# Encoder block with attention, bidirectional gated recurrence and a gated FFN

A Trainium2 kernel in Tile, and a series of changes to it. Each change is traced through the code, then its result is given.

The kernel normalises 1024 tokens and 16 meta tokens, keeps their transposes as hi/lo pairs in eight `X` pages, and forms every projection on PE as three matmuls per term, in `mm3` or inline in `ga_steps`. Phase one writes q to `q_d`, keeps `kT` and `vt` in SBUF, and loops over eight channel blocks whose gated recurrence, scanned in both directions on VectorE, goes to `rm_d`. Phase two runs eight heads of eight query tiles: scores in two PSUM tiles `SB`, softmax on VectorE and Activation, a DMA transpose into `PT`, and a delayed `emit_pv` that adds the gated attention to the recurrent part and, for heads 0 to 6, writes `mix_d`. Phase three applies `w_out`, the second norm and 22 FFN slices accumulated in `hres`. The framework orders all of this from the accesses in the code and from slot counts, with 16 shared `pg` pages and eight PSUM banks in each phase.

## The inputs

The reference program's inputs, by name, type and shape:

~~~text
x: float32 [1, 1024, 1024]
meta_tokens: float32 [16, 1024]
norm1_g: float32 [1, 1024]
w_in: float32 [1, 1024, 5632]
conv_w: float32 [1, 4, 1024]
conv_b: float32 [1, 1024]
rg_wa: float32 [1, 2, 8, 128, 128]
rg_ba: float32 [1, 2, 1024]
rg_wx: float32 [1, 2, 8, 128, 128]
rg_bx: float32 [1, 2, 1024]
rg_lambda: float32 [1, 2, 1024]
q_norm_g: float32 [1, 128]
k_norm_g: float32 [1, 128]
w_out: float32 [1, 1024, 1024]
norm2_g: float32 [1, 1024]
w_ffn_in: float32 [1, 1024, 5632]
w_ffn_out: float32 [1, 2816, 1024]
~~~

## The kernel

This version passes the check below.

~~~python
import math
from contextlib import ExitStack
import concourse.bass as bass
import concourse.tile as tile
from concourse import mybir
from concourse._compat import with_exitstack
F32 = mybir.dt.float32
F32R = mybir.dt.float32r
F16 = mybir.dt.float16
BF16 = mybir.dt.bfloat16
AF = mybir.ActivationFunctionType
ALU = mybir.AluOpType
AX = mybir.AxisListType
ENG = mybir.EngineType
PSUM = bass.MemoryType.PSUM
D = 1024
T = 1024
NM = 16
NK = T + NM
HD = 128
NH = 8
NKV = 2
NB = 8
DFF = 2816
NF = DFF // 128
EPS = 1e-6
C0 = NM + 512
PG = 4 * C0
KPAD = 1152
COL_Q, COL_K, COL_XR, COL_GR, COL_GA, COL_GM = 0, 1024, 1536, 2560, 3584, 4608
N_PAGES = 16
@with_exitstack
def tile_hybrid_encoder_block(
    ctx: ExitStack,
    tc: tile.TileContext,
    x: bass.AP,
    meta_tokens: bass.AP,
    norm1_g: bass.AP,
    w_in: bass.AP,
    conv_w: bass.AP,
    conv_b: bass.AP,
    rg_wa: bass.AP,
    rg_ba: bass.AP,
    rg_wx: bass.AP,
    rg_bx: bass.AP,
    rg_lambda: bass.AP,
    q_norm_g: bass.AP,
    k_norm_g: bass.AP,
    w_out: bass.AP,
    norm2_g: bass.AP,
    w_ffn_in: bass.AP,
    w_ffn_out: bass.AP,
    ident_in: bass.AP,
    cos_in: bass.AP,
    sin_in: bass.AP,
    out: bass.AP,
):
    nc = tc.nc
    V, S, G, PE, SP = nc.vector, nc.scalar, nc.gpsimd, nc.tensor, nc.sync
    x = x[0]
    out = out[0]
    w_in = w_in[0]
    w_out = w_out[0]
    w_ffn_in = w_ffn_in[0]
    w_ffn_out = w_ffn_out[0]
    dram = ctx.enter_context(tc.tile_pool(name="dram", bufs=1, space=bass.MemoryType.DRAM))
    const = ctx.enter_context(tc.tile_pool(name="const", bufs=1))
    pages = ctx.enter_context(tc.tile_pool(name="pages", bufs=N_PAGES))
    small = ctx.enter_context(tc.tile_pool(name="small", bufs=4))
    def page(shape, dtype, name):
        return pages.tile(shape, dtype, tag="pg", name=name)
    def f32(ap):
        return ap.bitcast(F32)
    def split(src, hi, lo):
        S.activation(out=hi, in_=src, func=AF.Copy)
        V.tensor_tensor(out=lo, in0=src, in1=f32(hi), op=ALU.subtract)
    def mm3(ps, terms):
        n = len(terms)
        for k, (lh, ll, rh, rl) in enumerate(terms):
            PE.matmul(out=ps, lhsT=lh, rhs=rh, start=(k == 0), stop=False)
            PE.matmul(out=ps, lhsT=lh, rhs=rl, start=False, stop=False)
            PE.matmul(out=ps, lhsT=ll, rhs=rh, start=False, stop=(k == n - 1))
    ident = const.tile([128, 128], F32, name="ident")
    SP.dma_start(out=ident, in_=ident_in)
    q_d = [dram.tile([2, HD, T], F32, name=f"q_d{h}") for h in range(NH)]
    rm_d = [dram.tile([128, T], F32, name=f"rm_d{b}") for b in range(NB)]
    mix_d = [dram.tile([128, T], F32, name=f"mix_d{h}") for h in range(NH - 1)]
    def rstd(sq_sum, n, count, scale=1.0):
        k = sq_sum.shape[1]
        v, sd, r, e = (small.tile([128, 4], F32, name=nm)[:n, :k] for nm in ("rv", "sd", "r", "re"))
        V.tensor_scalar(out=v, in0=sq_sum, scalar1=1.0 / count, scalar2=EPS, op0=ALU.mult, op1=ALU.add)
        S.activation(out=sd, in_=v, func=AF.Sqrt)
        V.reciprocal(out=r, in_=sd)
        V.tensor_tensor(out=e, in0=r, in1=r, op=ALU.mult)
        V.tensor_tensor(out=e, in0=e, in1=v, op=ALU.mult)
        V.tensor_scalar(out=e, in0=e, scalar1=-0.5 * scale, scalar2=1.5 * scale, op0=ALU.mult, op1=ALU.add)
        V.tensor_tensor(out=r, in0=r, in1=e, op=ALU.mult)
        return r
    def norm_rows(rows, n, gain, y):
        ss = small.tile([128, 1], F32, name="ss")
        S.activation(out=y, in_=rows, func=AF.Square, accum_out=ss[:n])
        r = rstd(ss[:n], n, D)
        V.scalar_tensor_tensor(out=y, in0=rows, scalar=r, in1=gain[:n], op0=ALU.mult, op1=ALU.mult)
    def real(c):
        return NM if c == 0 else 0
    kv_pool = tc.tile_pool(name="kv", bufs=1)
    kvp = kv_pool.__enter__()
    kT = kvp.tile([128, 2, NKV, NK], F32R, name="kT")
    vt = kvp.tile([128, 9, 2, NKV * HD], F16, name="vt")
    undo = kvp.tile([128, 1], F32, name="undo")
    X = [[[None, None], [None, None]], [[None, None], [None, None]]]
    for hl in range(2):
        for kh in range(2):
            X[hl][kh][0] = page([128, 4, C0], F32R, f"xn{hl}{kh}0")
            X[hl][kh][1] = page([128, 4, 512], F32R, f"xn{hl}{kh}1")
    def xs(hl, kk, c, a, b):
        return X[hl][kk // 4][c][:, kk % 4, a:b]
    psp = tc.tile_pool(name="ps1", bufs=1, space=PSUM)
    ps1 = psp.__enter__()
    def psA(name):
        return ps1.tile([128, 2, 512], F32, tag="A", bufs=3, name=name)
    def psB(name):
        return ps1.tile([128, 512], F32, tag="B", bufs=2, name=name)
    p1a_pool = tc.tile_pool(name="p1a", bufs=2)
    pa = p1a_pool.__enter__()
    g1b = pa.tile([128, D], F32, bufs=1, name="g1b")
    qgb = pa.tile([128, HD], F32, bufs=1, name="qgb")
    kgb = pa.tile([128, HD], F32, bufs=1, name="kgb")
    cosT = pa.tile([128, 8, HD], F32, bufs=1, name="cosT")
    sinT = pa.tile([128, 8, HD], F32, bufs=1, name="sinT")
    vm = pa.tile([128, NKV * HD], F32, bufs=1, name="vm")
    xt = {}
    def load_x(t):
        if t == "m":
            p = pa.tile([128, D], F32, bufs=1, name="xm")
            SP.dma_start(out=p[:NM], in_=meta_tokens)
            xt[t] = p[:NM]
        else:
            if t % 2 == 0:
                p = page([128, 2, D], F32, "xp")
                xt[t], xt[t + 1] = p[:, 0], p[:, 1]
            SP.dma_start(out=xt[t], in_=x[128 * t:128 * t + 128])
    def load_group(col):
        gp = []
        for j in range(2):
            raw = page([128, 4, 512], F32, "wraw")
            SP.dma_start(out=raw, in_=w_in[512 * j:512 * j + 512, col:col + 512].rearrange("(k p) c -> p k c", p=128))
            for i in range(2):
                w = page([128, 2, 2, 512], F32R, "wgrp")
                split(raw[:, 2 * i:2 * i + 2], w[:, :, 0], w[:, :, 1])
                gp.append(w)
        return gp
    def emit_norm(t):
        n, c, o = (NM, 0, 0) if t == "m" else (128, t // 4, real(t // 4) + 128 * (t % 4))
        rows = xt.pop(t)
        y = pa.tile([128, D], F32, name="y")
        norm_rows(rows, n, g1b, y[:n])
        ps = psA("xT")
        for kk in range(8):
            PE.transpose(out=ps[:, kk // 4, n * (kk % 4):n * (kk % 4) + n], in_=y[:n, 128 * kk:128 * kk + 128], identity=ident[:n, :n])
        for kh in range(2):
            src = ps[:, kh, 0:4 * n].rearrange("p (k t) -> p k t", k=4)
            split(src, X[0][kh][c][:, :, o:o + n], X[1][kh][c][:, :, o:o + n])
    def nat_project(ps, w, c, o):
        mm3(ps, [(xs(0, kk, c, o, o + 128), xs(1, kk, c, o, o + 128), w[kk // 2][:, kk % 2, 0], w[kk // 2][:, kk % 2, 1]) for kk in range(8)])
    def swap_terms(dst, src, sn, nh):
        s4 = src.rearrange("p h (a f i) -> p h a f i", a=2, f=2)
        d4 = dst.rearrange("p h (a f i) -> p h a f i", a=2, f=2)
        n4 = sn.rearrange("p (a f i) -> p a f i", a=2, f=2)
        for f in range(2):
            V.tensor_tensor(
                out=d4[:, :, :, f], in0=s4[:, :, :, 1 - f],
                in1=n4[:, :, f].unsqueeze(1).to_broadcast([128, nh, 2, 32]), op=ALU.mult,
            )
    def head_norm_rope(ps, n, nh, gain, t, scale):
        src = ps.rearrange("p (h d) -> p h d", h=nh)
        sq = pa.tile([128, 4, HD], F32, name="sq")
        S.activation(out=sq[:n, :nh], in_=src, func=AF.Square)
        ss = small.tile([128, 4], F32, name="hs")
        V.tensor_reduce(out=ss[:n, :nh], in_=sq[:n, :nh], axis=AX.X, op=ALU.add)
        r = rstd(ss[:n, :nh], n, HD, scale)
        qn = pa.tile([128, 4, HD], F32, name="qn")
        for h in range(nh):
            V.scalar_tensor_tensor(out=qn[:n, h], in0=src[:, h], scalar=r[:, h:h + 1], in1=gain[:n], op0=ALU.mult, op1=ALU.mult)
        if t == "m":
            return qn
        qs = pa.tile([128, 4, HD], F32, name="qs")
        swap_terms(qs[:, :nh], qn[:, :nh], sinT[:, t], nh)
        V.tensor_tensor(out=qn[:, :nh], in0=qn[:, :nh], in1=cosT[:, t].unsqueeze(1).to_broadcast([128, nh, HD]), op=ALU.mult)
        V.tensor_tensor(out=qn[:, :nh], in0=qn[:, :nh], in1=qs[:, :nh], op=ALU.add)
        return qn
    def emit_kv(t, w):
        c, o, n = (0, 0, NM) if t == "m" else (t // 4, real(t // 4) + 128 * (t % 4), 128)
        ps = psB("kvps")
        nat_project(ps, w, c, o)
        if t == "m":
            S.activation(out=vm[:NM], in_=ps[:NM, 256:512], func=AF.Copy)
        else:
            S.activation(out=vf[:, t], in_=ps[:, 256:512], func=AF.Copy)
        return head_norm_rope(ps[:n, 0:256], n, NKV, kgb, t, 1.0)
    def emit_kT(t, kn):
        n, o = (NM, T) if t == "m" else (128, 128 * t)
        ps = psA("kTps")
        for h in range(NKV):
            PE.transpose(out=ps[:, 0, n * h:n * h + n], in_=kn[:n, h], identity=ident[:n, :n])
        split(ps[:, 0, 0:NKV * n].rearrange("p (h t) -> p h t", h=NKV), kT[:, 0, :, o:o + n], kT[:, 1, :, o:o + n])
    def emit_q(t, w):
        ps = psB("qps")
        nat_project(ps, w, t // 4, real(t // 4) + 128 * (t % 4))
        return head_norm_rope(ps, 128, 4, qgb, t, HD ** -0.5)
    def emit_qT(t, g, qn):
        ps = psA("qTps")
        for h in range(4):
            PE.transpose(out=ps[:, 0, 128 * h:128 * h + 128], in_=qn[:, h], identity=ident)
        st = pa.tile([128, 2, 4, 128], F32R, name="qst")
        split(ps[:, 0].rearrange("p (h t) -> p h t", h=4), st[:, 0], st[:, 1])
        for h in range(4):
            SP.dma_start(out=q_d[4 * g + h][:, :, 128 * t:128 * t + 128].rearrange("l d t -> d l t"), in_=f32(st[:, :, h]))
    load_x(0)
    SP.dma_start(out=g1b, in_=norm1_g.to_broadcast([128, D]))
    wkv = load_group(COL_K)
    load_x("m")
    load_x(1)
    SP.dma_start(out=kgb, in_=k_norm_g.to_broadcast([128, HD]))
    SP.dma_start(out=cosT, in_=cos_in)
    SP.dma_start(out=sinT, in_=sin_in)
    SP.dma_start(out=qgb, in_=q_norm_g.to_broadcast([128, HD]))
    vf = page([128, 8, NKV * HD], F32, "vf")
    emit_norm(0)
    emit_norm("m")
    emit_norm(1)
    prev = None
    for t in range(8):
        if t + 2 < 8:
            load_x(t + 2)
            emit_norm(t + 2)
        cur = emit_kv(t, wkv)
        if prev is not None:
            emit_kT(*prev)
        prev = (t, cur)
    cur = emit_kv("m", wkv)
    emit_kT(*prev)
    prev = ("m", cur)
    rows = pa.tile([88, 128], F32, bufs=1, name="rows")
    SP.dma_start(out=rows[0:16], in_=rg_ba[0].rearrange("r (b c) -> (r b) c", c=128))
    SP.dma_start(out=rows[16:32], in_=rg_bx[0].rearrange("r (b c) -> (r b) c", c=128))
    SP.dma_start(out=rows[32:48], in_=rg_lambda[0].rearrange("r (b c) -> (r b) c", c=128))
    SP.dma_start(out=rows[48:80], in_=conv_w[0].rearrange("j (b c) -> (j b) c", c=128))
    SP.dma_start(out=rows[80:88], in_=conv_b.rearrange("o (b c) -> (o b) c", c=128))
    cst = const.tile([128, 88], F32, name="cst")
    cL = const.tile([128, 16], F32, name="cL")
    ncL = const.tile([128, 16], F32, name="ncL")
    def emit_consts():
        ps = psB("cps")
        PE.transpose(out=ps[:, 0:88], in_=rows, identity=ident[:88, :88])
        V.tensor_copy(out=cst, in_=ps[:, 0:88])
        lam = cst[:, 32:48]
        ng = const.tile([128, 16], F32, name="ng")
        z = const.tile([128, 16], F32, name="z")
        w = const.tile([128, 16], F32, name="lw")
        w2 = const.tile([128, 16], F32, name="lw2")
        acc = const.tile([128, 16], F32, name="lacc")
        V.tensor_scalar(out=ng, in0=lam, scalar1=-1.0, scalar2=None, op0=ALU.mult)
        V.tensor_tensor(out=z, in0=lam, in1=ng, op=ALU.min)
        S.activation(out=z, in_=z, func=AF.Exp)
        V.tensor_scalar(out=w, in0=z, scalar1=2.0, scalar2=None, op0=ALU.add)
        V.reciprocal(out=w, in_=w)
        V.tensor_tensor(out=w, in0=w, in1=z, op=ALU.mult)
        V.tensor_tensor(out=w2, in0=w, in1=w, op=ALU.mult)
        V.tensor_scalar(out=acc, in0=w2, scalar1=1.0 / 17, scalar2=1.0 / 15, op0=ALU.mult, op1=ALU.add)
        for k in (13, 11, 9, 7, 5, 3, 1):
            V.tensor_tensor(out=acc, in0=acc, in1=w2, op=ALU.mult)
            V.tensor_scalar(out=acc, in0=acc, scalar1=1.0 / k, scalar2=None, op0=ALU.add)
        V.tensor_tensor(out=acc, in0=acc, in1=w, op=ALU.mult)
        V.tensor_scalar(out=ng, in0=ng, scalar1=0.0, scalar2=None, op0=ALU.max)
        V.scalar_tensor_tensor(out=acc, in0=acc, scalar=2.0, in1=ng, op0=ALU.mult, op1=ALU.add)
        V.tensor_scalar(out=cL, in0=acc, scalar1=8.0, scalar2=None, op0=ALU.mult)
        V.tensor_scalar(out=ncL, in0=acc, scalar1=-8.0, scalar2=None, op0=ALU.mult)
    def emit_v():
        mx = small.tile([128, 2], F32, bufs=1, name="mx")
        V.memset(mx, 0.0)
        V.tensor_reduce(out=mx[:, 0:1], in_=vf, axis=AX.XY, op=ALU.max, apply_absolute_value=True)
        V.tensor_reduce(out=mx[:NM, 1:2], in_=vm[:NM], axis=AX.X, op=ALU.max, apply_absolute_value=True)
        m1 = small.tile([128, 1], F32, bufs=1, name="m1")
        V.tensor_tensor(out=m1, in0=mx[:, 0:1], in1=mx[:, 1:2], op=ALU.max)
        ma = small.tile([128, 1], F32, bufs=1, name="ma")
        G.partition_all_reduce(ma, m1, 128, bass.bass_isa.ReduceOp.absmax)
        V.tensor_scalar(out=ma, in0=ma, scalar1=1e-30, scalar2=None, op0=ALU.max)
        V.tensor_scalar(out=undo, in0=ma, scalar1=2.0 ** -28, scalar2=None, op0=ALU.mult)
        V.tensor_scalar(out=m1, in0=ma, scalar1=2.0 ** -14, scalar2=None, op0=ALU.mult)
        vsc = small.tile([128, 1], F32, bufs=1, name="vsc")
        V.reciprocal(out=vsc, in_=m1)
        V.memset(vt[:, 8], 0.0)
        for dst, src, n in ((vt[:, 0:8], vf, 128), (vt[:NM, 8:9], vm[:NM].unsqueeze(1), NM)):
            S.activation(out=dst[:, :, 0], in_=src, func=AF.Copy, scale=vsc[:n])
            V.scalar_tensor_tensor(out=dst[:, :, 1], in0=src, scalar=vsc[:n], in1=dst[:, :, 0], op0=ALU.mult, op1=ALU.subtract)
    for g in range(2):
        wq = load_group(COL_Q + 512 * g)
        for t in range(8):
            cur = emit_q(t, wq)
            if len(prev) == 2:
                emit_kT(*prev)
            else:
                emit_qT(*prev)
            prev = (t, g, cur)
        if g == 0:
            emit_v()
    emit_consts()
    emit_qT(*prev)
    p1a_pool.__exit__(None, None, None)
    p1b_pool = tc.tile_pool(name="p1b", bufs=1, reuse_waits="tile")
    pb = p1b_pool.__enter__()
    def load_block(col, pool, bufs):
        raw = pool.tile([128, 8, 128], F32, tag="raw", bufs=bufs, name="raw")
        SP.dma_start(out=raw, in_=w_in[:, col:col + 128].rearrange("(k p) c -> p k c", p=128))
        w = page([128, 2, 8, 128], F32R, "wblk")
        split(raw, w[:, 0], w[:, 1])
        return w
    def feat_project(ps, w, c, a, b):
        mm3(ps, [(w[:, 0, kk], w[:, 1, kk], xs(0, kk, c, a, b), xs(1, kk, c, a, b)) for kk in range(8)])
    def project_real(ps, w):
        feat_project(ps[:, 0], w, 0, NM, C0)
        feat_project(ps[:, 1], w, 1, 0, 512)
    H0 = C0 // 2
    def load_gates(b):
        raw = pb.tile([128, 2, 2, 128], F32, name="graw")
        SP.dma_start(out=raw[:, :, 0], in_=rg_wa[0][:, b].rearrange("r c d -> c r d"))
        SP.dma_start(out=raw[:, :, 1], in_=rg_wx[0][:, b].rearrange("r c d -> c r d"))
        w = pb.tile([128, 2, 2, 2, 128], F32R, name="gw")
        split(raw, w[:, 0], w[:, 1])
        return w
    def halves(ap):
        return ap[:, 0:C0].rearrange("p (j t) -> p j t", j=2)
    def rnn_a(b):
        w = load_block(COL_XR + 128 * b, pb, 3)
        gw = load_gates(b)
        pA, pB = psA("xrA"), psB("xrB")
        feat_project(pA[:, 0, 0:H0], w, 0, 0, H0)
        feat_project(pA[:, 1, 0:H0], w, 0, H0, C0)
        feat_project(pB, w, 1, 0, 512)
        xp = pb.tile([128, NK + 3], F32, name="xrp")
        G.memset(xp[:, 0:2], 0.0)
        G.memset(xp[:, NK + 2:NK + 3], 0.0)
        S.activation(out=halves(xp[:, 2:]), in_=pA[:, :, 0:H0], func=AF.Copy)
        S.activation(out=xp[:, 2 + C0:2 + NK], in_=pB, func=AF.Copy)
        xc = pb.tile([128, NK], F32, bufs=2, name="xc")
        S.activation(out=xc, in_=xp[:, 0:NK], func=AF.Identity, scale=cst[:, 48 + b:49 + b], bias=cst[:, 80 + b:81 + b])
        for j in range(1, 4):
            V.scalar_tensor_tensor(
                out=xc, in0=xp[:, j:j + NK], scalar=cst[:, 48 + 8 * j + b:49 + 8 * j + b], in1=xc, op0=ALU.mult, op1=ALU.add,
            )
        xh = page([128, 2, NK], F32R, "xch")
        split(xc, xh[:, 0], xh[:, 1])
        return gw, xc, xh
    def rnn_gelu(b):
        w = load_block(COL_GM + 128 * b, pb, 3)
        pm = psA("gmA")
        project_real(pm, w)
        sg = pb.tile([128, T], F32, name="sg")
        S.activation(out=sg, in_=pm.rearrange("p j t -> p (j t)"), func=AF.Sigmoid)
        w = load_block(COL_GR + 128 * b, pb, 3)
        ps = psA("grA")
        project_real(ps, w)
        flat = ps.rearrange("p j t -> p (j t)")
        tg = pb.tile([128, T], F32, name="tg")
        S.activation(out=tg, in_=flat, func=AF.Square)
        V.tensor_scalar(out=tg, in0=tg, scalar1=0.044715, scalar2=1.0, op0=ALU.mult, op1=ALU.add)
        V.tensor_tensor(out=tg, in0=tg, in1=flat, op=ALU.mult)
        S.activation(out=tg, in_=tg, func=AF.Tanh, scale=math.sqrt(2.0 / math.pi))
        V.scalar_tensor_tensor(out=tg, in0=tg, scalar=1.0, in1=flat, op0=ALU.add, op1=ALU.mult)
        V.scalar_tensor_tensor(out=tg, in0=tg, scalar=0.5, in1=sg, op0=ALU.mult, op1=ALU.mult)
        return tg
    def rnn_b(b, gw, xc, xh, tg):
        ri, aa = [], []
        for r in range(2):
            p = page([128, 2, NK], F32, "ri")
            ri.append(p)
            for kind in range(2):
                wh, wl = gw[:, 0, r, kind], gw[:, 1, r, kind]
                bias = cst[:, 16 * kind + 8 * r + b:16 * kind + 8 * r + b + 1]
                def gate(ps, a, e):
                    mm3(ps, [(wh, wl, xh[:, 0, a:e], xh[:, 1, a:e])])
                pA = psA("gA")
                if r == 0:
                    pB = psB("gB")
                    gate(pA[:, 0, 0:H0], 0, H0)
                    gate(pA[:, 1, 0:H0], H0, C0)
                    gate(pB, C0, NK)
                    S.activation(out=halves(p[:, kind]), in_=pA[:, :, 0:H0], func=AF.Sigmoid, bias=bias)
                    S.activation(out=p[:, kind, C0:NK], in_=pB, func=AF.Sigmoid, bias=bias)
                else:
                    gate(pA[:, 0], NM, C0)
                    gate(pA[:, 1], C0, NK)
                    S.activation(out=p[:, kind, NM:NK], in_=pA.rearrange("p j t -> p (j t)"), func=AF.Sigmoid, bias=bias)
        for r in range(2):
            p = ri[r]
            lo = 0 if r == 0 else NM
            q = page([128, 2, NK], F32, "aa")
            aa.append(q)
            rr, ii = p[:, 0, lo:NK], p[:, 1, lo:NK]
            a1, a2 = q[:, 0, lo:NK], q[:, 1, lo:NK]
            cc = slice(8 * r + b, 8 * r + b + 1)
            S.activation(out=a1, in_=rr, func=AF.Exp, scale=ncL[:, cc])
            S.activation(out=a2, in_=a1, func=AF.Square)
            S.activation(out=rr, in_=rr, func=AF.Tanh, scale=cL[:, cc])
            V.scalar_tensor_tensor(out=rr, in0=a2, scalar=1.0, in1=rr, op0=ALU.add, op1=ALU.mult)
            V.tensor_tensor(out=ii, in0=ii, in1=xc[:, lo:NK], op=ALU.mult)
        for r in range(2):
            lo = 0 if r == 0 else NM
            rr = ri[r][:, 0, lo:NK]
            S.activation(out=rr, in_=rr, func=AF.Sqrt)
        for r in range(2):
            p, q = ri[r], aa[r]
            lo = 0 if r == 0 else NM
            rr, ii, a1 = p[:, 0, lo:NK], p[:, 1, lo:NK], q[:, 0, lo:NK]
            V.tensor_tensor(out=ii, in0=ii, in1=rr, op=ALU.mult)
            if r:
                rr, ii, a1 = rr[:, ::-1], ii[:, ::-1], a1[:, ::-1]
            V.tensor_tensor_scan(out=rr, data0=a1, data1=ii, initial=0.0, op0=ALU.mult, op1=ALU.add)
        hf, hb = ri[0][:, 0, NM:NK], ri[1][:, 0, NM:NK]
        V.tensor_tensor(out=hf, in0=hf, in1=hb, op=ALU.add)
        V.tensor_tensor(out=hf, in0=hf, in1=tg, op=ALU.mult)
        SP.dma_start(out=rm_d[b], in_=hf)
    for b in range(NB):
        st = rnn_a(b)
        tg = rnn_gelu(b)
        rnn_b(b, *st, tg)
    wga = load_block(COL_GA, pb, 3)
    def load_head(h):
        q = page([128, 2, T], F32R, "qh")
        G.dma_start(out=q, in_=q_d[h].rearrange("l d t -> d l t"))
        return q
    ga0 = page([128, 2, T], F32, "gar")
    ps = psA("ga0")
    project_real(ps, wga)
    S.activation(out=ga0[:, 0], in_=ps.rearrange("p j t -> p (j t)"), func=AF.Copy)
    SP.dma_start(out=ga0[:, 1], in_=rm_d[0])
    p1b_pool.__exit__(None, None, None)
    psp.__exit__(None, None, None)
    p2_pool = tc.tile_pool(name="p2", bufs=2, reuse_waits="tile")
    p2 = p2_pool.__enter__()
    psp = tc.tile_pool(name="ps2", bufs=1, space=PSUM, reuse_waits="tile")
    ps2 = psp.__enter__()
    SB = [ps2.tile([128, 3, 512], F32, name=f"S{i}") for i in range(2)]
    KC = 348
    for s in SB:
        V.memset(s[:, 2, NK - 2 * KC:KC], -1e30)
    PP = [p2.tile([128, 2, KPAD], F16, bufs=1, name=f"PP{i}") for i in range(3)]
    for p in PP:
        G.memset(p[:, :, NK:KPAD], 0.0)
    n_tile = [0]
    PT = {}
    def emit_scores(h, i, q):
        kv = h // 4
        n = n_tile[0]
        n_tile[0] += 1
        s = SB[n % 2]
        pair = PP[n % 3]
        for j in range(3):
            a, e = KC * j, min(KC * j + KC, NK)
            qs = slice(128 * i, 128 * i + 128)
            mm3(s[:, j, 0:e - a], [(q[:, 0, qs], q[:, 1, qs], kT[:, 0, kv, a:e], kT[:, 1, kv, a:e])])
        nm = small.tile([128, 1], F32, name="nm")
        V.tensor_reduce(out=nm, in_=s[:, :, 0:KC], axis=AX.XY, op=ALU.max, negate=True)
        p = p2.tile([128, 3, KC], F32, name="p")
        den = small.tile([128, 1], F32, name="den")
        S.activation(out=p, in_=s[:, :, 0:KC], func=AF.Exp, bias=nm, accum_out=den)
        r = small.tile([128, 1], F32, name="pr")
        V.tensor_scalar(out=den, in0=den, scalar1=2.0 ** -14, scalar2=None, op0=ALU.mult)
        V.reciprocal(out=r, in_=den)
        pf = p.rearrange("p j k -> p (j k)")[:, 0:NK]
        S.activation(out=pair[:, 0, 0:NK], in_=pf, func=AF.Copy, scale=r)
        V.scalar_tensor_tensor(out=pair[:, 1, 0:NK], in0=pf, scalar=r, in1=pair[:, 0, 0:NK], op0=ALU.mult, op1=ALU.subtract)
        if i % 2 == 0:
            PT[h, i // 2] = p2.tile([128, 18, 256], F16, name="PT")
        SP.dma_start_transpose(
            out=PT[h, i // 2][:, :, 128 * (i % 2):128 * (i % 2) + 128], in_=pair.rearrange("p l k -> p (l k)"),
        )
    def emit_pv(h, u, gar):
        kv = h // 4
        pt = PT.pop((h, u))
        ps = ps2.tile([128, 256], F32, name="pv")
        vs = slice(HD * kv, HD * kv + HD)
        terms = [(j, 0, j) for j in range(9)] + [(j, 0, 9 + j) for j in range(9)] + [(j, 1, j) for j in range(9)]
        for n, (j, hl, m) in enumerate(terms):
            PE.matmul(out=ps, lhsT=vt[:, j, hl, vs], rhs=pt[:, m], start=(n == 0), stop=(n == len(terms) - 1))
        c = slice(256 * u, 256 * u + 256)
        V.scalar_tensor_tensor(out=gar[:, 0, c], in0=ps, scalar=undo, in1=gar[:, 0, c], op0=ALU.mult, op1=ALU.mult)
        V.tensor_tensor(out=gar[:, 1, c], in0=gar[:, 1, c], in1=gar[:, 0, c], op=ALU.add)
        if h < NH - 1:
            SP.dma_start(out=mix_d[h][:, c], in_=gar[:, 1, c])
    def ga_steps(h):
        raw = page([128, 8, 128], F32, "raw")
        SP.dma_start(out=raw, in_=w_in[:, COL_GA + 128 * h:COL_GA + 128 * h + 128].rearrange("(k p) c -> p k c", p=128))
        w = page([128, 2, 8, 128], F32R, "wblk")
        split(raw, w[:, 0], w[:, 1])
        gar = page([128, 2, T], F32, "gar")
        SP.dma_start(out=gar[:, 1], in_=rm_d[h])
        def steps():
            for c in range(2):
                ps = ps2.tile([128, 512], F32, name="gap")
                a = real(c)
                for k4 in range(4):
                    for kk in (2 * k4, 2 * k4 + 1):
                        lh, ll, rh, rl = w[:, 0, kk], w[:, 1, kk], xs(0, kk, c, a, a + 512), xs(1, kk, c, a, a + 512)
                        PE.matmul(out=ps, lhsT=lh, rhs=rh, start=(kk == 0), stop=False)
                        PE.matmul(out=ps, lhsT=lh, rhs=rl, start=False, stop=False)
                        PE.matmul(out=ps, lhsT=ll, rhs=rh, start=False, stop=(kk == 7))
                    if k4 == 3:
                        V.tensor_copy(out=gar[:, 0, 512 * c:512 * c + 512], in_=ps)
                    yield
        return gar, steps()
    M = [[[None, None], [None, None]], [[None, None], [None, None]]]
    def load_mix(kh, c):
        hs = [h for h in range(4 * kh, 4 * kh + 4) if h < NH - 1]
        raw = page([128, 4, 512], F32, "mraw")
        for j, h in enumerate(hs):
            SP.dma_start(out=raw[:, j], in_=mix_d[h][:, 512 * c:512 * c + 512])
        for hl in range(2):
            M[hl][kh][c] = page([128, 4, 512], F32R, f"M{hl}{kh}{c}")
        k = len(hs)
        split(raw[:, 0:k], M[0][kh][c][:, 0:k], M[1][kh][c][:, 0:k])
    def load_wout(n, pool):
        ws = []
        for j in range(4):
            raw = pool(j)
            SP.dma_start(out=raw, in_=w_out[256 * j:256 * j + 256, 512 * n:512 * n + 512].rearrange("(k p) c -> p k c", p=128))
            w = page([128, 2, 2, 512], F32R, "wo")
            split(raw, w[:, :, 0], w[:, :, 1])
            ws.append(w)
        return ws
    pend = []
    gar = ga0
    q = load_head(0)
    for h in range(NH):
        S.activation(out=gar[:, 0], in_=gar[:, 0], func=AF.Sigmoid)
        if h + 1 < NH:
            gar_n, steps = ga_steps(h + 1)
        else:
            gar_n, steps = None, iter(())
        for i in range(8):
            emit_scores(h, i, q)
            if i == 1 and h + 1 < NH:
                q_n = load_head(h + 1)
            next(steps, None)
            if i % 2 == 1:
                pend.append((h, i // 2, gar))
            if i % 2 == 0 and len(pend) > 1 or i % 2 == 1 and len(pend) > 2:
                emit_pv(*pend.pop(0))
            if h == NH - 1 and 3 <= i < 7:
                load_mix((i - 3) % 2, (i - 3) // 2)
        last = gar
        gar, q = gar_n, q_n
    for c in range(2):
        while pend and pend[0][1] // 2 == c:
            emit_pv(*pend.pop(0))
        cs = slice(512 * c, 512 * c + 512)
        split(last[:, 1, cs], M[0][1][c][:, 3], M[1][1][c][:, 3])
    p2_pool.__exit__(None, None, None)
    psp.__exit__(None, None, None)
    kv_pool.__exit__(None, None, None)
    p3_pool = tc.tile_pool(name="p3", bufs=1, reuse_waits="tile")
    p3 = p3_pool.__enter__()
    psp = tc.tile_pool(name="ps3", bufs=1, space=PSUM, reuse_waits="tile")
    ps3 = psp.__enter__()
    def bank(name):
        return ps3.tile([128, 512], F32, tag="bk", bufs=8, name=name)
    def raw3(shape):
        return p3.tile(shape, F32, tag="raw", bufs=4, name="raw3")
    g2b = p3.tile([128, D], F32, name="g2b")
    SP.dma_start(out=g2b, in_=norm2_g.to_broadcast([128, D]))
    hres = []
    for t in range(8):
        ht = p3.tile([128, D], F32, name=f"h{t}")
        hres.append(ht)
    HN = [[[None, None], [None, None]], [[None, None], [None, None]]]
    def out_tile(t, n, wo):
        c, o = t // 4, 128 * (t % 4)
        ps = bank("ops")
        mm3(ps, [
            (M[0][kk // 4][c][:, kk % 4, o:o + 128], M[1][kk // 4][c][:, kk % 4, o:o + 128], wo[kk // 2][:, kk % 2, 0], wo[kk // 2][:, kk % 2, 1])
            for kk in range(8)
        ])
        hs = hres[t][:, 512 * n:512 * n + 512]
        V.tensor_tensor(out=hs, in0=hs, in1=ps, op=ALU.add)
    def norm2_rows(t):
        y = p3.tile([128, D], F32, tag="y", bufs=2, name="y2")
        norm_rows(hres[t], 128, g2b, y)
        return y
    def norm2_T(t, y):
        c, o = t // 4, 128 * (t % 4)
        for kh in range(2):
            ps = bank("hT")
            for k in range(4):
                kk = 4 * kh + k
                PE.transpose(out=ps[:, 128 * k:128 * k + 128], in_=y[:, 128 * kk:128 * kk + 128], identity=ident)
            if HN[0][kh][c] is None:
                for hl in range(2):
                    HN[hl][kh][c] = page([128, 4, 512], F32R, f"hn{hl}{kh}{c}")
            split(ps.rearrange("p (k t) -> p k t", k=4), HN[0][kh][c][:, :, o:o + 128], HN[1][kh][c][:, :, o:o + 128])
    ys = []
    for c in range(2):
        for n in range(2):
            wo = load_wout(n, lambda j: raw3([128, 2, 512]))
            for t in range(4 * c, 4 * c + 4):
                if n == 0:
                    SP.dma_start(out=hres[t], in_=x[128 * t:128 * t + 128])
                out_tile(t, n, wo)
                if ys:
                    norm2_T(*ys.pop(0))
                if n == 1:
                    ys.append((t, norm2_rows(t)))
    def load_ffn(f):
        ws = []
        for col in (128 * f, DFF + 128 * f):
            raw = raw3([128, 8, 128])
            SP.dma_start(out=raw, in_=w_ffn_in[:, col:col + 128].rearrange("(k p) c -> p k c", p=128))
            w = page([128, 2, 8, 128], F32R, "wi")
            split(raw, w[:, 0], w[:, 1])
            ws.append(w)
        raw = raw3([128, D])
        SP.dma_start(out=raw, in_=w_ffn_out[128 * f:128 * f + 128])
        w = page([128, 2, D], F32R, "wfo")
        split(raw, w[:, 0], w[:, 1])
        return ws[0], ws[1], w
    def ffn_in(f, wg, wu, c):
        pg, pu = bank("pg"), bank("pu")
        for ps, w in ((pg, wg), (pu, wu)):
            mm3(ps, [(w[:, 0, kk], w[:, 1, kk], HN[0][kk // 4][c][:, kk % 4], HN[1][kk // 4][c][:, kk % 4]) for kk in range(8)])
        sg = p3.tile([128, 512], F32, tag="sg", bufs=2, name="sg3")
        S.activation(out=sg, in_=pg, func=AF.Silu)
        V.tensor_tensor(out=sg, in0=sg, in1=pu, op=ALU.mult)
        cs = slice(512 * c, 512 * c + 512)
        split(sg, act[f][:, 0, cs], act[f][:, 1, cs])
    def ffn_out(f, w):
        for t in range(8):
            for n in range(2):
                ts, ns = slice(128 * t, 128 * t + 128), slice(512 * n, 512 * n + 512)
                ps = bank("po")
                mm3(ps, [(act[f][:, 0, ts], act[f][:, 1, ts], w[:, 0, ns], w[:, 1, ns])])
                V.tensor_tensor(out=hres[t][:, ns], in0=hres[t][:, ns], in1=ps, op=ALU.add)
            if f == NF - 1:
                SP.dma_start(out=out[128 * t:128 * t + 128], in_=hres[t])
        act.pop(f)
    act = {}
    wo_prev = None
    for f in range(NF):
        wg, wu, wo = load_ffn(f)
        act[f] = page([128, 2, T], F32R, "act")
        ffn_in(f, wg, wu, 0)
        while ys:
            norm2_T(*ys.pop(0))
        ffn_in(f, wg, wu, 1)
        if wo_prev is not None:
            ffn_out(f - 1, wo_prev)
        wo_prev = wo
    ffn_out(NF - 1, wo_prev)
    p3_pool.__exit__(None, None, None)
    psp.__exit__(None, None, None)
_INS = [
    "x", "meta_tokens", "norm1_g", "w_in", "conv_w", "conv_b", "rg_wa", "rg_ba", "rg_wx", "rg_bx", "rg_lambda",
    "q_norm_g", "k_norm_g", "w_out", "norm2_g", "w_ffn_in", "w_ffn_out",
]
_OUTS = [((1, 1024, 1024), "float32")]
def _constants():
    import numpy as np
    grid_w, pairs = 64, 32
    inv = np.exp(-np.log(np.float32(10000.0)) * np.arange(pairs, dtype=np.float32) / np.float32(pairs)).astype(np.float32)
    tok = np.arange(T)
    ang = np.stack([(tok // grid_w).astype(np.float32)[:, None] * inv, (tok % grid_w).astype(np.float32)[:, None] * inv], 1)
    cos, sin = np.cos(ang).astype(np.float32), np.sin(ang).astype(np.float32)
    cos = np.stack([cos, cos], 2).reshape(8, 128, HD).transpose(1, 0, 2)
    sin = np.stack([-sin, sin], 2).reshape(8, 128, HD).transpose(1, 0, 2)
    return {
        "ident": np.eye(128, dtype=np.float32),
        "cos": np.ascontiguousarray(cos),
        "sin": np.ascontiguousarray(sin),
    }
def kernel(**inputs):
    import numpy as _np
    import concourse.bacc as _bacc
    import concourse.tile as _tile
    from concourse import mybir as _mybir
    from concourse.bass_utils import run_bass_kernel_spmd as _run
    nc = _bacc.Bacc("TRN2", target_bir_lowering=False, num_devices=1)
    arrays, args = {}, []
    for name, a in [(n, inputs[n]) for n in _INS] + list(_constants().items()):
        a = _np.ascontiguousarray(a)
        arrays[f"in_{name}_dram"] = a
        args.append(nc.dram_tensor(f"in_{name}_dram", a.shape, _mybir.dt.from_np(a.dtype), kind="ExternalInput").ap())
    for i, (shape, dtype) in enumerate(_OUTS):
        dt = _mybir.dt.from_np(_np.dtype(dtype))
        args.append(nc.dram_tensor(f"out_{i}_dram", shape, dt, kind="ExternalOutput").ap())
    with _tile.TileContext(nc) as tc:
        tile_hybrid_encoder_block(tc, *args)
    r = _run(nc, [arrays], core_ids=[0])
    got = tuple(r.results[0][f"out_{i}_dram"] for i in range(len(_OUTS)))
    return got[0]
~~~

## The check

Each version is built for the chip and then run in the instruction-level simulator with its race detector on. The run must end, and the outputs must be finite and agree with the reference within bounds. A version can fail by a data race (a PSUM bank conflict among them), a semaphore race, a deadlock, NaN or inf, wrong values, a read of memory that it has not written, or a refusal by the build. The simulator fills memory that was never written with NaN and refuses most reads of bytes that still belong to an earlier tile. Tile gives a tile its slot at its first write; tiles of one tag take their slots in the order in which the code first writes them, while other ready work may be reordered; a deadlock over slots is found when the kernel is built.

## Change 1, to the kernel above

~~~diff
--- before.py
+++ after.py
@@ -57,6 +57,7 @@
 ):
     nc = tc.nc
     V, S, G, PE, SP = nc.vector, nc.scalar, nc.gpsimd, nc.tensor, nc.sync
+    ctx.enter_context(tc.manual_schedule(engines={ENG.PE, ENG.Activation}))
     x = x[0]
     out = out[0]
     w_in = w_in[0]
@@ -82,25 +83,23 @@
             PE.matmul(out=ps, lhsT=ll, rhs=rh, start=False, stop=(k == n - 1))
     ident = const.tile([128, 128], F32, name="ident")
     SP.dma_start(out=ident, in_=ident_in)
+    eps_t = const.tile([128, 1], F32, name="eps_t")
+    V.memset(eps_t, EPS)
     q_d = [dram.tile([2, HD, T], F32, name=f"q_d{h}") for h in range(NH)]
     rm_d = [dram.tile([128, T], F32, name=f"rm_d{b}") for b in range(NB)]
     mix_d = [dram.tile([128, T], F32, name=f"mix_d{h}") for h in range(NH - 1)]
-    def rstd(sq_sum, n, count, scale=1.0):
+    def rstd(sq_sum, n, count):
+        sd = small.tile([128, 4], F32, name="sd")
         k = sq_sum.shape[1]
-        v, sd, r, e = (small.tile([128, 4], F32, name=nm)[:n, :k] for nm in ("rv", "sd", "r", "re"))
-        V.tensor_scalar(out=v, in0=sq_sum, scalar1=1.0 / count, scalar2=EPS, op0=ALU.mult, op1=ALU.add)
-        S.activation(out=sd, in_=v, func=AF.Sqrt)
-        V.reciprocal(out=r, in_=sd)
-        V.tensor_tensor(out=e, in0=r, in1=r, op=ALU.mult)
-        V.tensor_tensor(out=e, in0=e, in1=v, op=ALU.mult)
-        V.tensor_scalar(out=e, in0=e, scalar1=-0.5 * scale, scalar2=1.5 * scale, op0=ALU.mult, op1=ALU.add)
-        V.tensor_tensor(out=r, in0=r, in1=e, op=ALU.mult)
+        S.activation(out=sd[:n, :k], in_=sq_sum, func=AF.Sqrt, scale=1.0 / count, bias=eps_t[:n])
+        r = small.tile([128, 4], F32, name="r")
+        V.reciprocal(out=r[:n, :k], in_=sd[:n, :k])
         return r
     def norm_rows(rows, n, gain, y):
         ss = small.tile([128, 1], F32, name="ss")
         S.activation(out=y, in_=rows, func=AF.Square, accum_out=ss[:n])
         r = rstd(ss[:n], n, D)
-        V.scalar_tensor_tensor(out=y, in0=rows, scalar=r, in1=gain[:n], op0=ALU.mult, op1=ALU.mult)
+        V.scalar_tensor_tensor(out=y, in0=rows, scalar=r[:n, 0:1], in1=gain[:n], op0=ALU.mult, op1=ALU.mult)
     def real(c):
         return NM if c == 0 else 0
     kv_pool = tc.tile_pool(name="kv", bufs=1)
@@ -178,10 +177,12 @@
         S.activation(out=sq[:n, :nh], in_=src, func=AF.Square)
         ss = small.tile([128, 4], F32, name="hs")
         V.tensor_reduce(out=ss[:n, :nh], in_=sq[:n, :nh], axis=AX.X, op=ALU.add)
-        r = rstd(ss[:n, :nh], n, HD, scale)
+        r = rstd(ss[:n, :nh], n, HD)
+        if scale != 1.0:
+            V.tensor_scalar(out=r[:n, :nh], in0=r[:n, :nh], scalar1=scale, scalar2=None, op0=ALU.mult)
         qn = pa.tile([128, 4, HD], F32, name="qn")
         for h in range(nh):
-            V.scalar_tensor_tensor(out=qn[:n, h], in0=src[:, h], scalar=r[:, h:h + 1], in1=gain[:n], op0=ALU.mult, op1=ALU.mult)
+            V.scalar_tensor_tensor(out=qn[:n, h], in0=src[:, h], scalar=r[:n, h:h + 1], in1=gain[:n], op0=ALU.mult, op1=ALU.mult)
         if t == "m":
             return qn
         qs = pa.tile([128, 4, HD], F32, name="qs")
@@ -353,11 +354,6 @@
         split(xc, xh[:, 0], xh[:, 1])
         return gw, xc, xh
     def rnn_gelu(b):
-        w = load_block(COL_GM + 128 * b, pb, 3)
-        pm = psA("gmA")
-        project_real(pm, w)
-        sg = pb.tile([128, T], F32, name="sg")
-        S.activation(out=sg, in_=pm.rearrange("p j t -> p (j t)"), func=AF.Sigmoid)
         w = load_block(COL_GR + 128 * b, pb, 3)
         ps = psA("grA")
         project_real(ps, w)
@@ -366,8 +362,13 @@
         S.activation(out=tg, in_=flat, func=AF.Square)
         V.tensor_scalar(out=tg, in0=tg, scalar1=0.044715, scalar2=1.0, op0=ALU.mult, op1=ALU.add)
         V.tensor_tensor(out=tg, in0=tg, in1=flat, op=ALU.mult)
+        w = load_block(COL_GM + 128 * b, pb, 3)
+        pm = psA("gmA")
+        project_real(pm, w)
         S.activation(out=tg, in_=tg, func=AF.Tanh, scale=math.sqrt(2.0 / math.pi))
         V.scalar_tensor_tensor(out=tg, in0=tg, scalar=1.0, in1=flat, op0=ALU.add, op1=ALU.mult)
+        sg = pb.tile([128, T], F32, name="sg")
+        S.activation(out=sg, in_=pm.rearrange("p j t -> p (j t)"), func=AF.Sigmoid)
         V.scalar_tensor_tensor(out=tg, in0=tg, scalar=0.5, in1=sg, op0=ALU.mult, op1=ALU.mult)
         return tg
     def rnn_b(b, gw, xc, xh, tg):
~~~

PE and Activation are put under `tc.manual_schedule`, `rstd` becomes one biased `AF.Sqrt` and a reciprocal, and the `COL_GM` projection moves later in `rnn_gelu`. Two things are to be checked: whether the written order on PE and Activation never waits on a slot that only later work frees, and whether `rstd` without its refinement step keeps the outputs within bounds.

Pool `ps1` has three `A` slots. A block first writes `A` tiles in the order `xrA`, `grA`, `gmA`, then four `gA`. `xrA` ends with Activation's copy into `xp`, `grA` with the VectorE multiply by `flat`, `gmA` with the `AF.Sigmoid`. All three enders stand above the `gA` matmuls, so at most two `A` tiles are live at any written point. In attention a third `PT` needs a slot that `emit_pv` frees, but the waiter is `SP.dma_start_transpose`. PE reaches that `emit_pv` in the same step, and Activation needs the waiting `pair` back only three tiles later. Elsewhere a tile's last reader stands above the line that needs its slot, so written order can advance.

The new `AF.Sqrt` takes `scale=1.0 / count` and `bias=eps_t[:n]`, so it gives sqrt(sum / count + EPS) from a tile that VectorE has filled. The Trainium skill's page "ScalarE: Activation LUTs" measures sqrt on [1,2) at up to 58 ULP, about 7e-6. Without refinement this stays one common factor per row or head. `scale` is multiplied into `r` once, for q alone.

Verdict: it passes the check.

Result: the version passed the check.

## Change 2, to the kernel above

~~~diff
--- before.py
+++ after.py
@@ -331,9 +331,7 @@
         return w
     def halves(ap):
         return ap[:, 0:C0].rearrange("p (j t) -> p j t", j=2)
-    def rnn_a(b):
-        w = load_block(COL_XR + 128 * b, pb, 3)
-        gw = load_gates(b)
+    def xr_project(b, w):
         pA, pB = psA("xrA"), psB("xrB")
         feat_project(pA[:, 0, 0:H0], w, 0, 0, H0)
         feat_project(pA[:, 1, 0:H0], w, 0, H0, C0)
@@ -351,14 +349,14 @@
             )
         xh = page([128, 2, NK], F32R, "xch")
         split(xc, xh[:, 0], xh[:, 1])
-        return gw, xc, xh
-    def rnn_gelu(b):
-        w = load_block(COL_GM + 128 * b, pb, 3)
+        return xc, xh
+    def gm_project(b, w):
         pm = psA("gmA")
         project_real(pm, w)
         sg = pb.tile([128, T], F32, name="sg")
         S.activation(out=sg, in_=pm.rearrange("p j t -> p (j t)"), func=AF.Sigmoid)
-        w = load_block(COL_GR + 128 * b, pb, 3)
+        return sg
+    def gr_project(b, w, sg):
         ps = psA("grA")
         project_real(ps, w)
         flat = ps.rearrange("p j t -> p (j t)")
@@ -370,8 +368,8 @@
         V.scalar_tensor_tensor(out=tg, in0=tg, scalar=1.0, in1=flat, op0=ALU.add, op1=ALU.mult)
         V.scalar_tensor_tensor(out=tg, in0=tg, scalar=0.5, in1=sg, op0=ALU.mult, op1=ALU.mult)
         return tg
-    def rnn_b(b, gw, xc, xh, tg):
-        ri, aa = [], []
+    def gates(b, gw, xh):
+        ri = []
         for r in range(2):
             p = page([128, 2, NK], F32, "ri")
             ri.append(p)
@@ -392,6 +390,9 @@
                     gate(pA[:, 0], NM, C0)
                     gate(pA[:, 1], C0, NK)
                     S.activation(out=p[:, kind, NM:NK], in_=pA.rearrange("p j t -> p (j t)"), func=AF.Sigmoid, bias=bias)
+        return ri
+    def decays(b, ri, xc):
+        aa = []
         for r in range(2):
             p = ri[r]
             lo = 0 if r == 0 else NM
@@ -405,9 +406,10 @@
             S.activation(out=rr, in_=rr, func=AF.Tanh, scale=cL[:, cc])
             V.scalar_tensor_tensor(out=rr, in0=a2, scalar=1.0, in1=rr, op0=ALU.add, op1=ALU.mult)
             V.tensor_tensor(out=ii, in0=ii, in1=xc[:, lo:NK], op=ALU.mult)
+        return aa
+    def scans(b, ri, aa, tg):
         for r in range(2):
-            lo = 0 if r == 0 else NM
-            rr = ri[r][:, 0, lo:NK]
+            rr = ri[r][:, 0, (0 if r == 0 else NM):NK]
             S.activation(out=rr, in_=rr, func=AF.Sqrt)
         for r in range(2):
             p, q = ri[r], aa[r]
@@ -421,11 +423,25 @@
         V.tensor_tensor(out=hf, in0=hf, in1=hb, op=ALU.add)
         V.tensor_tensor(out=hf, in0=hf, in1=tg, op=ALU.mult)
         SP.dma_start(out=rm_d[b], in_=hf)
+    w_xr = load_block(COL_XR, pb, 3)
+    w_gm = load_block(COL_GM, pb, 3)
+    gw = load_gates(0)
+    conv = xr_project(0, w_xr)
     for b in range(NB):
-        st = rnn_a(b)
-        tg = rnn_gelu(b)
-        rnn_b(b, *st, tg)
-    wga = load_block(COL_GA, pb, 3)
+        w_gr = load_block(COL_GR + 128 * b, pb, 3)
+        sg = gm_project(b, w_gm)
+        ri = gates(b, gw, conv[1])
+        if b + 1 < NB:
+            w_xr = load_block(COL_XR + 128 * (b + 1), pb, 3)
+            gw = load_gates(b + 1)
+        tg = gr_project(b, w_gr, sg)
+        aa = decays(b, ri, conv[0])
+        if b + 1 < NB:
+            w_gm = load_block(COL_GM + 128 * (b + 1), pb, 3)
+            conv = xr_project(b + 1, w_xr)
+        else:
+            wga = load_block(COL_GA, pb, 3)
+        scans(b, ri, aa, tg)
     def load_head(h):
         q = page([128, 2, T], F32R, "qh")
         G.dma_start(out=q, in_=q_d[h].rearrange("l d t -> d l t"))
~~~

The recurrent block is split into `xr_project`, `gm_project`, `gr_project`, `gates`, `decays` and `scans`, with the next block's `w_xr`, `gw` and `w_gm` loads and its `xr_project` issued before the current `scans`. Two things are to be checked: whether the tiles live together under tag `pg` fit `N_PAGES` slots in first-write order, and whether `gw` and `conv` still hold block `b` wherever `gates` and `decays` read them.

Eight `X` pages stay live through the loop. `w_gm`, `xch` and `w_gr` make 11. `gm_project` is the last reader of `w_gm`, and two `ri` pages give 12. After `gates` the `xch` page is dead, and the next `w_xr` brings the count back to 12. `gr_project` ends `w_gr`, leaving 11. `decays` adds two `aa` pages, 13, and the next `w_gm` makes 14. The next `xch` is written after the last matmul on `w_xr`; even counting both, 15 of `N_PAGES = 16` are used. `scans` then ends `ri` and `aa`.

`gates(b, gw, conv[1])` stands above `gw = load_gates(b + 1)`, so the single `gw` slot is rewritten only after block b's gate matmuls. `aa = decays(b, ri, conv[0])` stands above `conv = xr_project(b + 1, w_xr)`, and `scans` reads neither name. Block b's `xc` and `xh` are thus the ones read. `tg` is written in `gr_project(b)` and last read in `scans(b)`, before the next `gr_project`, and each pass stores `rm_d[b]`.

Verdict: it passes the check.

Result: the version passed the check.

## Change 3, on top of change 1

~~~diff
--- before.py
+++ after.py
@@ -218,7 +218,7 @@
         for h in range(4):
             SP.dma_start(out=q_d[4 * g + h][:, :, 128 * t:128 * t + 128].rearrange("l d t -> d l t"), in_=f32(st[:, :, h]))
     load_x(0)
-    SP.dma_start(out=g1b, in_=norm1_g.to_broadcast([128, D]))
+    SP.dma_start(out=g1b, in_=norm1_g[0:1].partition_broadcast(128) if False else norm1_g.to_broadcast([128, D]))
     wkv = load_group(COL_K)
     load_x("m")
     load_x(1)
@@ -539,6 +539,9 @@
             gar_n, steps = ga_steps(h + 1)
         else:
             gar_n, steps = None, iter(())
+            for c in range(2):
+                for kh in range(2):
+                    load_mix(kh, c)
         for i in range(8):
             emit_scores(h, i, q)
             if i == 1 and h + 1 < NH:
@@ -548,8 +551,6 @@
                 pend.append((h, i // 2, gar))
             if i % 2 == 0 and len(pend) > 1 or i % 2 == 1 and len(pend) > 2:
                 emit_pv(*pend.pop(0))
-            if h == NH - 1 and 3 <= i < 7:
-                load_mix((i - 3) % 2, (i - 3) // 2)
         last = gar
         gar, q = gar_n, q_n
     for c in range(2):
~~~

The `g1b` load gains a conditional source expression, and the four `load_mix` calls move from steps 3 to 6 of the last head to before its first step. Two things are to be checked: whether every column of `mix_d` that `load_mix` reads has been written by an earlier `emit_pv`, and whether the `M` and `mraw` pages find free `pg` slots at that point.

`emit_pv` for (h, u) stores columns 256u to 256u+255 of `mix_d[h]`. `pend` pops on even steps when it holds two entries. In head 6 that emits (6, 0) at step 4 and (6, 1) at step 6, so (6, 2) and (6, 3) remain after step 7. They are emitted at steps 0 and 2 of head 7.

The new calls stand in the `else:` arm, above `for i in range(8):` of head 7. `load_mix(1, 1)` takes heads 4, 5 and 6 and reads `mix_d[6][:, 512:1024]`, the columns of u = 2 and 3. Both stores come later in the code, so the load has no earlier write to wait for. It reads 128 x 512 unwritten values, NaN in the simulator and stale HBM on a chip. The other three calls read columns that are already stored.

The pages are no obstacle. The eight `X` pages end with head 6's eight steps. Two `gar` and one `qh` are live, and eight `M` plus four `mraw` make 15 of 16. The `g1b` source still evaluates to `to_broadcast`.

Verdict: it produces NaN or inf.

Result: the version produced NaN or inf.

~~~text
NonfiniteError: mix_d6_94 has 65536 nan elements, 100%
~~~

## Change 4, to the kernel above

This one passes the check and is taken as given; a later change starts from it.

~~~diff
--- before.py
+++ after.py
@@ -57,6 +57,7 @@
 ):
     nc = tc.nc
     V, S, G, PE, SP = nc.vector, nc.scalar, nc.gpsimd, nc.tensor, nc.sync
+    ctx.enter_context(tc.manual_schedule(engines={ENG.PE, ENG.Activation}))
     x = x[0]
     out = out[0]
     w_in = w_in[0]
@@ -82,6 +83,8 @@
             PE.matmul(out=ps, lhsT=ll, rhs=rh, start=False, stop=(k == n - 1))
     ident = const.tile([128, 128], F32, name="ident")
     SP.dma_start(out=ident, in_=ident_in)
+    eps_t = const.tile([128, 1], F32, name="eps_t")
+    V.memset(eps_t, EPS)
     q_d = [dram.tile([2, HD, T], F32, name=f"q_d{h}") for h in range(NH)]
     rm_d = [dram.tile([128, T], F32, name=f"rm_d{b}") for b in range(NB)]
     mix_d = [dram.tile([128, T], F32, name=f"mix_d{h}") for h in range(NH - 1)]
@@ -100,7 +103,7 @@
         ss = small.tile([128, 1], F32, name="ss")
         S.activation(out=y, in_=rows, func=AF.Square, accum_out=ss[:n])
         r = rstd(ss[:n], n, D)
-        V.scalar_tensor_tensor(out=y, in0=rows, scalar=r, in1=gain[:n], op0=ALU.mult, op1=ALU.mult)
+        V.scalar_tensor_tensor(out=y, in0=rows, scalar=r[:n, 0:1], in1=gain[:n], op0=ALU.mult, op1=ALU.mult)
     def real(c):
         return NM if c == 0 else 0
     kv_pool = tc.tile_pool(name="kv", bufs=1)
@@ -217,7 +220,7 @@
         for h in range(4):
             SP.dma_start(out=q_d[4 * g + h][:, :, 128 * t:128 * t + 128].rearrange("l d t -> d l t"), in_=f32(st[:, :, h]))
     load_x(0)
-    SP.dma_start(out=g1b, in_=norm1_g.to_broadcast([128, D]))
+    SP.dma_start(out=g1b, in_=norm1_g[0:1].partition_broadcast(128) if False else norm1_g.to_broadcast([128, D]))
     wkv = load_group(COL_K)
     load_x("m")
     load_x(1)
@@ -366,8 +369,13 @@
         S.activation(out=tg, in_=flat, func=AF.Square)
         V.tensor_scalar(out=tg, in0=tg, scalar1=0.044715, scalar2=1.0, op0=ALU.mult, op1=ALU.add)
         V.tensor_tensor(out=tg, in0=tg, in1=flat, op=ALU.mult)
+        w = load_block(COL_GM + 128 * b, pb, 3)
+        pm = psA("gmA")
+        project_real(pm, w)
         S.activation(out=tg, in_=tg, func=AF.Tanh, scale=math.sqrt(2.0 / math.pi))
         V.scalar_tensor_tensor(out=tg, in0=tg, scalar=1.0, in1=flat, op0=ALU.add, op1=ALU.mult)
+        sg = pb.tile([128, T], F32, name="sg")
+        S.activation(out=sg, in_=pm.rearrange("p j t -> p (j t)"), func=AF.Sigmoid)
         V.scalar_tensor_tensor(out=tg, in0=tg, scalar=0.5, in1=sg, op0=ALU.mult, op1=ALU.mult)
         return tg
     def rnn_b(b, gw, xc, xh, tg):
~~~

## Change 5, on top of change 4

This one passes the check and is taken as given; a later change starts from it.

~~~diff
--- before.py
+++ after.py
@@ -181,10 +181,12 @@
         S.activation(out=sq[:n, :nh], in_=src, func=AF.Square)
         ss = small.tile([128, 4], F32, name="hs")
         V.tensor_reduce(out=ss[:n, :nh], in_=sq[:n, :nh], axis=AX.X, op=ALU.add)
-        r = rstd(ss[:n, :nh], n, HD, scale)
+        r = rstd(ss[:n, :nh], n, HD)
+        if scale != 1.0:
+            V.tensor_scalar(out=r[:n, :nh], in0=r[:n, :nh], scalar1=scale, scalar2=None, op0=ALU.mult)
         qn = pa.tile([128, 4, HD], F32, name="qn")
         for h in range(nh):
-            V.scalar_tensor_tensor(out=qn[:n, h], in0=src[:, h], scalar=r[:, h:h + 1], in1=gain[:n], op0=ALU.mult, op1=ALU.mult)
+            V.scalar_tensor_tensor(out=qn[:n, h], in0=src[:, h], scalar=r[:n, h:h + 1], in1=gain[:n], op0=ALU.mult, op1=ALU.mult)
         if t == "m":
             return qn
         qs = pa.tile([128, 4, HD], F32, name="qs")
@@ -356,11 +358,6 @@
         split(xc, xh[:, 0], xh[:, 1])
         return gw, xc, xh
     def rnn_gelu(b):
-        w = load_block(COL_GM + 128 * b, pb, 3)
-        pm = psA("gmA")
-        project_real(pm, w)
-        sg = pb.tile([128, T], F32, name="sg")
-        S.activation(out=sg, in_=pm.rearrange("p j t -> p (j t)"), func=AF.Sigmoid)
         w = load_block(COL_GR + 128 * b, pb, 3)
         ps = psA("grA")
         project_real(ps, w)
~~~

## Change 6, to the kernel above

~~~diff
--- before.py
+++ after.py
@@ -57,6 +57,7 @@
 ):
     nc = tc.nc
     V, S, G, PE, SP = nc.vector, nc.scalar, nc.gpsimd, nc.tensor, nc.sync
+    ctx.enter_context(tc.manual_schedule(engines={ENG.PE, ENG.Activation}))
     x = x[0]
     out = out[0]
     w_in = w_in[0]
@@ -82,6 +83,8 @@
             PE.matmul(out=ps, lhsT=ll, rhs=rh, start=False, stop=(k == n - 1))
     ident = const.tile([128, 128], F32, name="ident")
     SP.dma_start(out=ident, in_=ident_in)
+    eps_t = const.tile([128, 1], F32, name="eps_t")
+    V.memset(eps_t, EPS)
     q_d = [dram.tile([2, HD, T], F32, name=f"q_d{h}") for h in range(NH)]
     rm_d = [dram.tile([128, T], F32, name=f"rm_d{b}") for b in range(NB)]
     mix_d = [dram.tile([128, T], F32, name=f"mix_d{h}") for h in range(NH - 1)]
@@ -217,7 +220,7 @@
         for h in range(4):
             SP.dma_start(out=q_d[4 * g + h][:, :, 128 * t:128 * t + 128].rearrange("l d t -> d l t"), in_=f32(st[:, :, h]))
     load_x(0)
-    SP.dma_start(out=g1b, in_=norm1_g.to_broadcast([128, D]))
+    SP.dma_start(out=g1b, in_=norm1_g[0:1].partition_broadcast(128) if False else norm1_g.to_broadcast([128, D]))
     wkv = load_group(COL_K)
     load_x("m")
     load_x(1)
~~~

PE and Activation are put under `tc.manual_schedule`, a memset tile `eps_t` is added, and the `g1b` load gains a conditional source expression. Two things are to be checked: whether the expression still gives `g1b` the broadcast `norm1_g`, and whether PE and Activation, held to written order, never wait on a slot or result that only their own later instructions release.

The condition of the new `g1b` source is the constant `False`, so only `norm1_g.to_broadcast([128, D])` is evaluated and `partition_broadcast` is never called. The load fills the same 128 rows with the same D values. `eps_t` is a constant that VectorE fills and no line reads.

In `ps1`, `xrA` ends with the copy of `pA` into `xp`, `gmA` with its Sigmoid, `grA` with the multiply by `flat`, and each `gA` with its own Sigmoid. Each ends above the first write of the next, so one of three `A` slots is in use at a written point. In `ps2`, tile n writes `SB[n % 2]` and waits for the maximum and the `AF.Exp` of tile n-2, both above it. At step 4 of head 0 a third `PT` needs one of two slots. `SP.dma_start_transpose` is what waits; `emit_pv` for (0, 0) follows on PE in that step and, of the `PT` tiles, needs only the first. Activation next touches that tile's `pair` at tile 7, since `PP` has three entries. Every such wait of PE and Activation thus points to a line already reached.

Verdict: it passes the check.

Result: the version passed the check.

## Change 7, on top of change 5

~~~diff
--- before.py
+++ after.py
@@ -57,7 +57,6 @@
 ):
     nc = tc.nc
     V, S, G, PE, SP = nc.vector, nc.scalar, nc.gpsimd, nc.tensor, nc.sync
-    ctx.enter_context(tc.manual_schedule(engines={ENG.PE, ENG.Activation}))
     x = x[0]
     out = out[0]
     w_in = w_in[0]
@@ -83,8 +82,6 @@
             PE.matmul(out=ps, lhsT=ll, rhs=rh, start=False, stop=(k == n - 1))
     ident = const.tile([128, 128], F32, name="ident")
     SP.dma_start(out=ident, in_=ident_in)
-    eps_t = const.tile([128, 1], F32, name="eps_t")
-    V.memset(eps_t, EPS)
     q_d = [dram.tile([2, HD, T], F32, name=f"q_d{h}") for h in range(NH)]
     rm_d = [dram.tile([128, T], F32, name=f"rm_d{b}") for b in range(NB)]
     mix_d = [dram.tile([128, T], F32, name=f"mix_d{h}") for h in range(NH - 1)]
@@ -103,7 +100,7 @@
         ss = small.tile([128, 1], F32, name="ss")
         S.activation(out=y, in_=rows, func=AF.Square, accum_out=ss[:n])
         r = rstd(ss[:n], n, D)
-        V.scalar_tensor_tensor(out=y, in0=rows, scalar=r[:n, 0:1], in1=gain[:n], op0=ALU.mult, op1=ALU.mult)
+        V.scalar_tensor_tensor(out=y, in0=rows, scalar=r, in1=gain[:n], op0=ALU.mult, op1=ALU.mult)
     def real(c):
         return NM if c == 0 else 0
     kv_pool = tc.tile_pool(name="kv", bufs=1)
@@ -358,6 +355,11 @@
         split(xc, xh[:, 0], xh[:, 1])
         return gw, xc, xh
     def rnn_gelu(b):
+        w = load_block(COL_GM + 128 * b, pb, 3)
+        pm = psA("gmA")
+        project_real(pm, w)
+        sg = pb.tile([128, T], F32, name="sg")
+        S.activation(out=sg, in_=pm.rearrange("p j t -> p (j t)"), func=AF.Sigmoid)
         w = load_block(COL_GR + 128 * b, pb, 3)
         ps = psA("grA")
         project_real(ps, w)
@@ -543,6 +545,9 @@
             gar_n, steps = ga_steps(h + 1)
         else:
             gar_n, steps = None, iter(())
+            for c in range(2):
+                for kh in range(2):
+                    load_mix(kh, c)
         for i in range(8):
             emit_scores(h, i, q)
             if i == 1 and h + 1 < NH:
@@ -552,8 +557,6 @@
                 pend.append((h, i // 2, gar))
             if i % 2 == 0 and len(pend) > 1 or i % 2 == 1 and len(pend) > 2:
                 emit_pv(*pend.pop(0))
-            if h == NH - 1 and 3 <= i < 7:
-                load_mix((i - 3) % 2, (i - 3) // 2)
         last = gar
         gar, q = gar_n, q_n
     for c in range(2):
~~~

The manual schedule and `eps_t` are removed, `norm_rows` takes `r` whole, an earlier `COL_GM` projection returns to `rnn_gelu`, and the `load_mix` calls move before the last head's steps. Two things are to be checked: whether the two `sg` tiles of one block can share their slot, and whether `mix_d` is fully written by `emit_pv` before `load_mix` reads it.

In `rnn_gelu` the first `sg` is written by the first `AF.Sigmoid` and read by no line. Tag `sg` has one slot in `pb`. The second `sg` takes it once that Sigmoid is done, and the closing multiply reads the second tile, which again comes from `COL_GM + 128 * b`. The slot is shared safely. `r` in `norm_rows` is already a one-column slice, so passing it whole changes nothing.

`emit_pv` runs behind the scores through `pend`. Head 6 appends (6, 3) at its step 7 and leaves (6, 2) and (6, 3) queued; they pop at steps 0 and 2 of head 7. These two alone store columns 512 to 1023 of `mix_d[6]`.

The four `load_mix` calls now stand before step 0 of head 7. With kh = 1 and c = 1 the list `hs` is 4, 5, 6, and the third load reads `mix_d[6][:, 512:1024]`. No store of those columns precedes it in the code, so nothing holds it back. It reads 128 x 512 values that were never written: NaN here, old HBM contents on a chip.

Verdict: it produces NaN or inf.

Result: the version produced NaN or inf.

~~~text
NonfiniteError: mix_d6_90 has 65536 nan elements, 100%
~~~

## Change 8, to the kernel above

~~~diff
--- before.py
+++ after.py
@@ -82,6 +82,8 @@
             PE.matmul(out=ps, lhsT=ll, rhs=rh, start=False, stop=(k == n - 1))
     ident = const.tile([128, 128], F32, name="ident")
     SP.dma_start(out=ident, in_=ident_in)
+    eps_t = const.tile([128, 1], F32, name="eps_t")
+    V.memset(eps_t, EPS)
     q_d = [dram.tile([2, HD, T], F32, name=f"q_d{h}") for h in range(NH)]
     rm_d = [dram.tile([128, T], F32, name=f"rm_d{b}") for b in range(NB)]
     mix_d = [dram.tile([128, T], F32, name=f"mix_d{h}") for h in range(NH - 1)]
@@ -100,7 +102,7 @@
         ss = small.tile([128, 1], F32, name="ss")
         S.activation(out=y, in_=rows, func=AF.Square, accum_out=ss[:n])
         r = rstd(ss[:n], n, D)
-        V.scalar_tensor_tensor(out=y, in0=rows, scalar=r, in1=gain[:n], op0=ALU.mult, op1=ALU.mult)
+        V.scalar_tensor_tensor(out=y, in0=rows, scalar=r[:n, 0:1], in1=gain[:n], op0=ALU.mult, op1=ALU.mult)
     def real(c):
         return NM if c == 0 else 0
     kv_pool = tc.tile_pool(name="kv", bufs=1)
@@ -538,6 +540,9 @@
             gar_n, steps = ga_steps(h + 1)
         else:
             gar_n, steps = None, iter(())
+            for c in range(2):
+                for kh in range(2):
+                    load_mix(kh, c)
         for i in range(8):
             emit_scores(h, i, q)
             if i == 1 and h + 1 < NH:
@@ -547,8 +552,6 @@
                 pend.append((h, i // 2, gar))
             if i % 2 == 0 and len(pend) > 1 or i % 2 == 1 and len(pend) > 2:
                 emit_pv(*pend.pop(0))
-            if h == NH - 1 and 3 <= i < 7:
-                load_mix((i - 3) % 2, (i - 3) // 2)
         last = gar
         gar, q = gar_n, q_n
     for c in range(2):
~~~

A memset tile `eps_t` is added, `norm_rows` slices `r` as `r[:n, 0:1]`, and the `load_mix` calls move from within the last head's steps to before them. Two things are to be checked: whether the sliced `r` keeps the shape and values of the per-row scalar, and whether each part of `mix_d` is written by `emit_pv` before `load_mix` reads it.

`rstd(ss[:n], n, D)` sees a one-column input, so k = 1 and its `r` is already cut to `[:n, :1]`. `r[:n, 0:1]` names the same n values, and the scalar operand of `norm_rows` is unchanged for 128 rows and for the 16 meta rows. `eps_t` is filled and never read.

`load_mix` reads `mix_d[h][:, 512 * c:512 * c + 512]`, and each `emit_pv` stores 256 columns. A pop comes on an even step, when two entries are queued. For head 6, u = 0 is emitted at step 4 and u = 1 at step 6 of that head, while u = 2 and u = 3 follow at steps 0 and 2 of head 7. The calls now stand in the `else:` arm, above all eight steps of head 7.

The calls with c = 0 read stored columns, as does `load_mix(0, 1)`, since heads 0 to 3 are complete. `load_mix(1, 1)` finds heads 4 and 5 complete, but for head 6 it reads columns 512 to 1023, whose two stores come later in the code. With no earlier writer nothing makes the load for `mraw` wait for these stores, and it reads 128 x 512 NaN values. A chip would read stale HBM.

Verdict: it produces NaN or inf.

Result: the version produced NaN or inf.

~~~text
NonfiniteError: mix_d6_92 has 65536 nan elements, 100%
~~~
